# A change to a kernel

A Trainium2 kernel in raw Bass. Each change is traced through the code before it is run; then its result is given, and at the end why.

## The inputs

From the reference program:

~~~python
D_MODEL = 1024
BATCH = 1
SEQ = 256
DEPTH = 2
N_META = 16
Q_BLOCK = 128
ROPE_THETA = 500000.0
RMS_EPS = 1e-6
MLA_HEADS = 8
MLA_NOPE = 64
MLA_ROPE = 32
MLA_V = 64
MLA_Q_RANK = 384
MLA_KV_RANK = 256
DIFF_HEADS = 4
DIFF_DH = 64
DIFF_ROPE = DIFF_DH // 4
D_FF = -(-(8 * D_MODEL) // (3 * 256)) * 256
COL_Q_LAT = MLA_Q_RANK
COL_KV_LAT = MLA_KV_RANK
COL_K_ROPE = MLA_ROPE
COL_DIFF_Q = DIFF_HEADS * 2 * DIFF_DH
COL_DIFF_K = DIFF_HEADS * 2 * DIFF_DH
COL_DIFF_V = DIFF_HEADS * 2 * DIFF_DH
COL_GATE_A = D_MODEL
COL_GATE_B = D_MODEL
IN_COLS = COL_Q_LAT + COL_KV_LAT + COL_K_ROPE + COL_DIFF_Q + COL_DIFF_K + COL_DIFF_V + COL_GATE_A + COL_GATE_B
kernel_name = "hybrid_mla_diffattn_gated_block"
_drawn_inputs = setup_inputs
def setup_inputs(seed: int = 0) -> dict:
    key = jax.random.key(seed)
    ks = jax.random.split(key, 20)
    f32 = jnp.float32
    def w(k, shape, fan_in):
        return jax.random.normal(k, shape, f32) * (fan_in ** -0.5)
    def gain(k, shape):
        return 1.0 + 0.02 * jax.random.normal(k, shape, f32)
    return {
        "x": jax.random.normal(ks[0], (BATCH, SEQ, D_MODEL), f32),
        "meta_tokens": jax.random.normal(ks[1], (N_META, D_MODEL), f32),
        "norm_mix_pre": gain(ks[2], (DEPTH, D_MODEL)),
        "norm_mix_post": gain(ks[3], (DEPTH, D_MODEL)),
        "norm_ffn_pre": gain(ks[4], (DEPTH, D_MODEL)),
        "norm_ffn_post": gain(ks[5], (DEPTH, D_MODEL)),
        "w_in": w(ks[6], (DEPTH, D_MODEL, IN_COLS), D_MODEL),
        "mla_q_norm": gain(ks[7], (DEPTH, MLA_Q_RANK)),
        "mla_kv_norm": gain(ks[8], (DEPTH, MLA_KV_RANK)),
        "mla_w_uq": w(ks[9], (DEPTH, MLA_Q_RANK, MLA_HEADS * (MLA_NOPE + MLA_ROPE)), MLA_Q_RANK),
        "mla_w_ukv": w(ks[10], (DEPTH, MLA_KV_RANK, MLA_HEADS * (MLA_NOPE + MLA_V)), MLA_KV_RANK),
        "w_o_mla": w(ks[11], (DEPTH, MLA_HEADS * MLA_V, D_MODEL), MLA_HEADS * MLA_V),
        "diff_lambda": 0.1 * jax.random.normal(ks[12], (DEPTH, 4, DIFF_DH), f32),
        "diff_subln": gain(ks[13], (DEPTH, 2 * DIFF_DH)),
        "w_o_diff": w(ks[14], (DEPTH, DIFF_HEADS * 2 * DIFF_DH, D_MODEL), DIFF_HEADS * 2 * DIFF_DH),
        "w_out": w(ks[15], (DEPTH, D_MODEL, D_MODEL), D_MODEL),
        "w_gate_up": w(ks[16], (DEPTH, D_MODEL, 2 * D_FF), D_MODEL),
        "w_down": w(ks[17], (DEPTH, D_FF, D_MODEL), D_FF),
    }
def setup_inputs(seed=0):
    import zlib
    import numpy as np
    out = dict(_drawn_inputs(seed))
    spreads = {}
    factors = {'norm_ffn_post': 3.379,
     'mla_q_norm': 8.0,
     'mla_kv_norm': 7.302,
     'diff_lambda': 8.0,
     'diff_subln': 7.788}
    for name, (base, spread) in spreads.items():
        noise = np.random.default_rng([zlib.crc32(name.encode()), seed]).standard_normal(out[name].shape)
        drawn = base * np.exp(spread * noise) if base else spread * noise
        out[name] = __import__('jax').numpy.asarray(drawn.astype(out[name].dtype))
    for name, factor in factors.items():
        out[name] = (out[name] * factor).astype(out[name].dtype)
    return out
~~~

## The kernel

This version passes the check below. Parts that the changes do not touch are left out, as marked.

~~~python
import concourse.bass as bass
from concourse import mybir
from contextlib import ExitStack
import math
import numpy as np
P = 128
D_MODEL, SEQ, DEPTH, N_META = 1024, 256, 2, 16
TOK = SEQ + N_META
MLA_HEADS, NOPE, ROPE, MLA_V = 8, 64, 32, 64
Q_RANK, KV_RANK = 384, 256
DIFF_HEADS, DIFF_DH = 4, 64
DIFF_ROPE = DIFF_DH // 4
D_FF = -(-(8 * D_MODEL) // (3 * 256)) * 256
THETA, EPS = 500000.0, 1e-6
MLA_SCALE = 1.0 / math.sqrt(NOPE + ROPE)
DIFF_SCALE = 1.0 / math.sqrt(DIFF_DH)
# ... lines 17 to 20 left out
FC = D_FF // P
# ... lines 22 to 27 left out
RING, RAW, AHEAD, BANKS = 8, 4, 6, 4
# ... lines 29 to 48 left out
NORMS = 7
PRE_MIX, NQ, NKV, NDIFF, POST_MIX, PRE_FFN, POST_FFN = range(NORMS)
# ... lines 51 to 61 left out
G_MIXPRE, G_MIXPOST, G_FFNPRE, G_FFNPOST, G_Q, G_KV, G_SUB = 0, 8, 16, 24, 32, 35, 37
GAINS = 38
# ... lines 64 to 97 left out
        self.bank, self.before = [], []
# ... lines 99 to 124 left out
def build_trunk(nc: bass.Bass, xT, x_rows, first_weights, weights, lam_in, consts, gain_rows, out):
# ... lines 126 to 129 left out
    with ctx:
        base = -(-nc.sbuf_base // 32) * 32
        def place(at, tensors):
            made = []
            for name, shape, dt in tensors:
                size = int(np.prod(shape[1:])) * (2 if dt == bf16 else 4)
                made.append(nc.alloc_sbuf_tensor_at(name, shape, dt, offset=at))
                at += -(-size // 32) * 32
            return made, at
        (w_raw, w_hi, w_lo, x_sb, hh, hl, y, rstd_h, rstd_q, acc, sq, rc_d, rs_d, rc_q, rs_q,
         cst, identb, maskb, small, pm_room, tres), at = place(base, [
            ("w_raw", [P, RAW, SLOT], f32), ("w_hi", [P, RING, SLOT], f32r), ("w_lo", [P, RING, SLOT], f32r),
            ("x_sb", [P, GAIN_COLS + KC * TOK], f32), ("h_hi", [P, KC, TOK], f32r), ("h_lo", [P, KC, TOK], f32r),
            ("y", [P, KC, TOK], f32),
            ("rstd_h", [P, TOK], f32), ("rstd_q", [P, TOK], f32), ("acc", [P, 2, TOK], f32), ("sq", [P, 2, TOK], f32),
# ... lines 145 to 151 stand in the diff
        assert _ <= base + 4 * ((RAW + 2 * RING) * SLOT + GAIN_COLS + 4 * KC * TOK + 6 * TOK)
        key_rotary_slots = [plan.slot[l, "lat", 5] for l in range(DEPTH)]
        kr_low, kr_sum = pm_room[0:ROPE, 0, :], pm_room[64:96, 1, :]
        lat_tmp_at = at - 4 * 3 * TOK
        r = x_sb[:, GAIN_COLS:].rearrange("p (k t) -> p k t", k=KC)
        gain = x_sb[:, 0:DEPTH * GAINS].rearrange("p (l g) -> p l g", l=DEPTH)
        rstd_kv = tres
        att0 = at
        (q_t, dqk, v_tok, gates), at = place(att0, [
# ... lines 161 to 163 left out
        k_t = nc.alloc_sbuf_tensor_at("k_t", [P, MLA_HEADS, TOK], f32, offset=base + 4 * ((RAW + 2 * RING) * SLOT + GAIN_COLS + 3 * KC * TOK))
# ... lines 165 to 170 left out
        (am_hi, am_lo, od), _ = place(v_at, [("am_hi", [P, 4, TOK], f32r), ("am_lo", [P, 4, TOK], f32r),
                                             ("od", [P, DIFF_HEADS, TOK], f32)])
        assert _ <= at
        (b_t,), at = place(at, [("b_t", [P, 4, TOK], f32)])
        (pm,), _ = place(lat_tmp_at, [("pm", [16, 3, 256], f32)])
        (maskmb,), _ = place(gates_last_at, [("maskmb", [16, 256], bf16)])
        rot = {"dq": b_t, "dk": gates[:, 8:12, :], "uq": gates[:, 6:8, :]}
        q_rot = gates[:, 4:6, :]
        krope = dv_t[:, 0, :]
        (w_first,), _ = place(att0, [("w_first", [P, FIRST * SLOT], f32)])
        (x_tok, x_sq), _ = place(att0 + 4 * 16 * TOK, [("x_tok", [P, 3, D_MODEL], f32), ("x_sq", [P, 3, D_MODEL], f32)])
        dqk_at = att0 + 4 * MLA_HEADS * TOK
        (od_hi, od_lo), _ = place(dqk_at, [("od_hi", [P, 4, TOK], f32r), ("od_lo", [P, 4, TOK], f32r)])
# ... lines 184 to 191 stand in the diff
        (o_tok, o_sq), _ = place(base + 4 * ((RAW + 2 * RING) * SLOT + GAIN_COLS + KC * TOK), [("o_tok", [P, 2, D_MODEL], f32), ("o_sq", [P, 2, D_MODEL], f32)])
        assert _ <= base + 4 * ((RAW + 2 * RING) * SLOT + GAIN_COLS + 3 * KC * TOK)
        assert _ <= nc.sbuf_usable_end
        turned = y.rearrange("p k t -> p (k t)")[:, 0:KC * SEQ].rearrange("p (m j) -> p m j", j=32)
        turn = nc.dram_tensor("turn", (4 * 64, 8 * 4 * 32), f32).ap()
        ident = cst[:, 0:P]
# ... lines 198 to 200 left out
        eps = small[:, 0:1]
        ones = small[:, 1:2]
        neglam = small[:, 2:4]
        lam_e = small[:, 4:8]
        std = [small[:, 8 + 4 * i:12 + 4 * i] for i in range(2)]
        rec = [small[:, 20 + 4 * i:24 + 4 * i] for i in range(2)]
        mx = [small[:, 56 + 4 * i:60 + 4 * i] for i in range(2)]
        sm = [small[:, 64 + 4 * i:68 + 4 * i] for i in range(2)]
        mxm = small[0:16, 40:56]
        lamp = small[:, 76:80]
# ... lines 211 to 216 stand in the diff
        x_sum = small[:, 56:59]
        o_bias, o_std, o_rec = small[:, 12:14], small[:, 14:16], small[:, 16:18]
        od_sq = b_t.rearrange("p a b -> p (a b)")
        head_part, head_std, head_rec = (pm_room[:, 0, 64 * i:64 * i + 34] for i in range(3))
        lam_raw = gates.rearrange("p a b -> p (a b)")[:, 12 * TOK:12 * TOK + 4 * DEPTH * DIFF_DH]
        ps = [ctx.enter_context(nc.psum_tensor(f"bank{i}", [P, 512], f32)) for i in range(8)]
        def sem(name):
            return ctx.enter_context(nc.semaphore(name))
        piece_in = [sem(f"piece_in{q}") for q in range(len(PIECES))]
        rows_in, row_squared = sem("rows_in"), sem("row_squared")
        piece_hi, piece_lo = sem("piece_hi"), sem("piece_lo")
        raw_in = [sem(f"raw_in{i}") for i in range(RAW)]
        x_in = [sem(f"x_in{q}") for q in range(5)]
        id_in, tables_in, mask_in, lam_loaded, out_done = (sem(n) for n in ("id_in", "tables_in", "mask_in", "lam_loaded", "out_done"))
        hi_ready, lo_ready = sem("hi_ready"), sem("lo_ready")
        pe_done, tile_free, act_free = sem("pe_done"), sem("tile_free"), sem("act_free")
        dve_step = sem("dve_step")
        warm_ready, const_ready, lam_ready, lam_exp = sem("warm_ready"), sem("const_ready"), sem("lam_ready"), sem("lam_exp")
        sq_ready, sq_added = sem("sq_ready"), sem("sq_added")
        norm_sum, norm_std, norm_rec, norm_bc, norm_ready = (sem(n) for n in ("norm_sum", "norm_std", "norm_rec", "norm_bc", "norm_ready"))
# ... lines 237 to 242 stand in the diff
        v_ready, v_copied = sem("v_ready"), sem("v_copied")
        v_padded, probs_padded = sem("v_padded"), sem("probs_padded")
        meta_half, meta_scores, meta_shift, meta_exp = (sem(n) for n in ("meta_half", "meta_scores", "meta_shift", "meta_exp"))
        meta_probs, meta_pt, meta_copied, meta_placed = sem("meta_probs"), sem("meta_pt"), sem("meta_copied"), sem("meta_placed")
        probs_first = sem("probs_first")
        scores_ready, negmax_ready, exp_ready, probs_ready = (sem(n) for n in ("scores_ready", "negmax_ready", "exp_ready", "probs_ready"))
        pt_ready, pt_copied, pv_ready, out_hi, out_copied = (sem(n) for n in ("pt_ready", "pt_copied", "pv_ready", "out_hi", "out_copied"))
        eps_ready = sem("eps_ready")
        od_summed = sem("od_summed")
        od_squared, od_ready, od_hi_ready, od_lo_ready = sem("od_squared"), sem("od_ready"), sem("od_hi_ready"), sem("od_lo_ready")
        sig_ready, mix_ready, mix_hi, mix_lo = sem("sig_ready"), sem("mix_ready"), sem("mix_hi"), sem("mix_lo")
        gain_rows_in, r_turned, r_tok_ready = sem("gain_rows_in"), sem("r_turned"), sem("r_tok_ready")
        r_sent = sem("r_sent")
        o_done, o_summed, o_biased, o_rooted, o_scaled, o_inverse, o_ready = (
            sem(n) for n in ("o_done", "o_summed", "o_biased", "o_rooted", "o_scaled", "o_inverse", "o_ready"))
        silu_done, ff_prod, ff_hi_ready, ff_lo_ready = sem("silu_done"), sem("ff_prod"), sem("ff_hi_ready"), sem("ff_lo_ready")
# ... lines 259 to 266 left out
        def emptied(engine, t, more=0):
            by, count = plan.emptied[t]
            engine.wait_ge(act_free if by == "act" else tile_free, count + more)
# ... lines 270 to 281 left out
        def first_gain(b):
            g, l = nxt(b)
            return gain[:, l, g:g + 1]
# ... lines 285 to 287 left out
        def _(sp):
            def load(n, width, i=None, per=0):
# ... lines 290 to 292 left out
                src = weights[bass.ds(m * P, P), 0:width] if i is not None else weights[m * P:(m + 1) * P, 0:width]
                sp.dma_start(w_raw[:, n % RAW, 0:width], src).then_inc(raw_in[n % RAW], 16)
# ... lines 295 to 336 left out
        def _(act):
            def split(n, i=None, per=0):
# ... lines 339 to 342 left out
                if n >= RING:
                    act.wait_ge(pe_done, plan.slot_done[n - RING] + u)
                if i is None and n in key_rotary_slots:
                    raw, pair = key_rotary_weights(n)
                    act.activation(pair[:, :, 0:ROPE], raw, ACT.Copy).then_inc(hi_ready, 1)
                    return
                act.activation(w_hi[:, n % RING, :], w_raw[:, n % RAW, :], ACT.Copy).then_inc(hi_ready, 1)
            def square(K, c, src, t0):
                if c == 0:
                    if K >= 3:
                        act.wait_ge(norm_sum, K - 2)
                    dst = acc[:, K % 2, t0:]
                else:
                    if plan.sq_free[K, c]:
                        how, value = plan.sq_free[K, c]
                        act.wait_ge(sq_added if how == "add" else norm_sum, value)
                    dst = sq[:, plan.sq_place[K, c], t0:]
                act.activation(dst, src, ACT.Square).then_inc(sq_ready, 1)
            def latent_root(K, bank, width, t0):
# ... lines 362 to 365 left out
                for c in range(n):
                    mm = act.activation(std[K % 2][:, c:c + 1], ps[bank][:, c:c + 1], ACT.Sqrt, bias=eps_h[:, c + 3 - n:c + 4 - n], scale=1.0 / width)
                mm.then_inc(norm_std, 1)
            def latent_eps(K):
                act.wait_ge(norm_std, K + 1)
                act.activation(eps_h, std[K % 2][:, 0:len(CH)], ACT.Square, scale=math.sqrt(EPS)).then_inc(eps_ready, 1)
            def latent(l, i):
# ... lines 373 to 377 left out
                square(K, i if i < QC else i - QC, ps[bank_of(t)][:, c0:TOK], c0)
                act.activation(lat_hi[:, i, c0:], ps[bank_of(t)][:, c0:TOK], ACT.Copy,
                               scale=gain[:, l, G_Q + i:G_Q + i + 1]).then_inc(lat_ready_hi, 1)
            def root(K, bank, width, t0, heads=1, col=0):
                act.wait_ge(norm_sum, K)
                if K >= 2:
                    act.wait_ge(norm_rec, K - 1)
                n = heads * len(token_chunks(t0))
                act.activation(std[K % 2][:, 0:n], ps[bank][:, col:col + n], ACT.Sqrt, bias=eps, scale=1.0 / width).then_inc(norm_std, 1)
# ... lines 387 to 408 stand in the diff
            act.wait_ge(const_ready, 1)
            act.activation(idle_act, eps, ACT.Sqrt)
            def first_hi(*chunks):
                for c in chunks:
                    act.wait_ge(x_in[X_OF[c]], 16)
                    act.activation(hh[:, c, :], r[:, c, :], ACT.Copy, scale=gain[:, 0, G_MIXPRE + c:G_MIXPRE + c + 1]).then_inc(h_hi, 1)
            def piece_split(i):
                act.wait_ge(piece_in[i], 16)
                a, b = PIECES[i]
                ins = act.activation(w_hi[:, 0:FIRST, a * P:b * P], piece_of(w_first, a, b), ACT.Copy)
# ... lines 419 to 445 left out
            act.activation(std[0][:, 0:len(CH)], x_sum, ACT.Sqrt, bias=eps, scale=1.0 / D_MODEL).then_inc(norm_std, 1)
            latent_eps(PRE_MIX)
            latent(0, 4)
            for l in range(DEPTH):
                t0, K0 = T0(l), NORMS * l
                S = lambda name, i=0: plan.slot[l, name, i]
                TL = lambda name, i=0: plan.tile[l, name, i]
                for i in range(6):
# ... lines 454 to 457 left out
                    if i == (5 if l else 3):
                        act.wait_ge(pe_done, plan.tile_done[TL("lat") + 5])
                        act.activation(kr_low, ps[bank_of(TL("lat") + 5)][ROPE:2 * ROPE, 0:TOK], ACT.Copy).then_inc(kr_copied, 1)
# ... lines 461 to 493 left out
                def exps(u):
                    for m, (bank, e, s) in enumerate(maps_of(u)):
                        act.wait_ge(negmax_ready, MAPS * l + first_map(u) + m + 1)
                        for part, (a, b) in enumerate(((B0, B1), (A0, A1))):
                            scale = DIFF_SCALE if u < DIFF_HEADS else pscale[:, part:part + 1]
                            last = act.activation(e[:, a:b], ps[bank][:, a:b], ACT.Exp, bias=mx[u % 2][:, s + part:s + part + 1],
                                                  scale=scale, accum_out=sm[u % 2][:, s + part:s + part + 1])
# ... lines 501 to 602 left out
                def hi_ff(j, i=None):
                    p = 0 if i is None else 4 * i
                    act.wait_ge(ff_prod, FC * l + j + 1 + p)
                    dst = ff_hi[:, j, t0:] if i is None else ff_hi[:, bass.ds(4 * i + j, 1), t0:]
                    src = pbuf[:, j % 2, t0:] if i is None else pbuf[:, j % 2:j % 2 + 1, t0:]
                    act.activation(dst, src, ACT.Copy).then_inc(ff_hi_ready, 1)
# ... lines 609 to 637 left out
            for c in range(2):
# ... lines 639 to 644 left out
                act.activation(o_std[:, c:c + 1], o_sum[:, 2 * c + 1:2 * c + 2], ACT.Sqrt, bias=o_bias[:, c:c + 1], scale=1.0 / D_MODEL).then_inc(o_rooted, 1)
        @block.gpsimd
        def _(pool):
            def sum_squares(K, t0):
                for c in range(1, CHUNKS[K % NORMS] - (K in PE_ADDS)):
                    pool.wait_ge(sq_ready, plan.sq0[K] + c + 1)
                    if c > 1:
                        pool.wait_ge(sq_added, plan.add0[K] + c - 1)
# ... lines 653 to 660 stand in the diff
                else:
                    pool.wait_ge(rope_done, 4 * l + i)
                pool.wait_ge(rope_in, 4 * l + i + 1)
                pool.tensor_tensor(dst, dst, src, ALU.add).then_inc(rope_done, 1)
            def constants_cast():
                pool.wait_ge(id_in, 16)
# ... lines 667 to 671 left out
                pool.tensor_copy(maskmb[:, 128:256], stage[0:16, 1, 0:128]).then_inc(const_ready, 1)
            for l in range(DEPTH):
# ... lines 674 to 676 left out
                if l == 0:
                    constants_cast()
                    pool.wait_ge(const_ready, 2)
# ... lines 680 to 697 left out
                pool.wait_ge(norm_bc, K0 + NDIFF + 1)
                for d in range(DIFF_HEADS):
                    w = TOK - t0
                    pool.tensor_tensor(od[:, d, t0:], head_rstd[:, d * w:(d + 1) * w], od[:, d, t0:], ALU.mult).then_inc(od_ready, 1)
                for m in range(KC):
                    emptied(pool, plan.tile[l, "ob", m])
                    pool.tensor_tensor(gates[:, 8 + m, t0:], gates[:, 8 + m, t0:], gates[:, m, t0:], ALU.add).then_inc(mix_ready, 1)
# ... lines 705 to 707 left out
                def product(j, i=None):
# ... lines 709 to 715 left out
                    pool.tensor_tensor(pbuf[:, j % 2, t0:], sbuf_[:, j % 2, t0:], ubuf[:, j % 2, t0:], ALU.mult).then_inc(ff_prod, 1)
# ... lines 717 to 726 left out
        def _(dve):
            steps = [0]
            def step(ins):
                steps[0] += 1
                ins.then_inc(dve_step, 1)
                return steps[0]
            def after(v):
                dve.wait_ge(dve_step, v)
            def split(n, i=None, per=0):
# ... lines 736 to 739 left out
                if i is None and n in key_rotary_slots:
                    raw, pair = key_rotary_weights(n)
                    dve.tensor_tensor(pair[:, :, ROPE:], raw, pair[:, :, 0:ROPE].bitcast(f32), ALU.subtract).then_inc(lo_ready, 1)
                    return
                dve.tensor_tensor(w_lo[:, n % RING, :], w_raw[:, n % RAW, :], w_hi[:, n % RING, :].bitcast(f32),
                                  ALU.subtract).then_inc(lo_ready, 1)
            def recip(K, t0, heads=1):
                n = heads * len(token_chunks(t0))
                dve.wait_ge(norm_std, K + 1)
                if K >= 2:
                    dve.wait_ge(norm_bc, K - 1)
                dve.reciprocal(rec[K % 2][:, 0:n], std[K % 2][:, 0:n]).then_inc(norm_rec, 1)
            def take(K, bank, dst, t0):
                dve.wait_ge(norm_bc, K + 1)
                dve.tensor_copy(dst[:, t0:], ps[bank][:, 64 + t0:64 + TOK]).then_inc(norm_ready, 1)
            def evac(t, dst, factor, rows=slice(0, P), t0=0):
                dve.wait_ge(pe_done, plan.tile_done[t])
                dve.tensor_tensor(dst, ps[bank_of(t)][rows, t0:TOK], factor, ALU.mult).then_inc(tile_free, 1)
            def lo_part(b, c, g, l, t0):
                dve.wait_ge(h_hi, made_before(b, c) + 1)
                dve.scalar_tensor_tensor(out=hl[:, c, t0:], in0=r[:, c, t0:], scalar=gain[:, l, g + c:g + c + 1],
# ... lines 761 to 772 stand in the diff
                    ins = dve.scalar_tensor_tensor(out=parts[c % 2][:, t0:], in0=y[:, c, t0:], scalar=gain[:, lp, gp + c:gp + c + 1],
                                                   in1=ps[7][:, 64 + t0:64 + TOK], op0=ALU.mult, op1=ALU.mult)
                    if c < KC - 1:
                        made[c] = step(ins)
                    else:
                        ins.then_inc(norm_ready, 1)
                def add(c):
                    if c < KC - 1:
                        after(made[c])
                    else:
                        dve.wait_ge(norm_ready, K + 1)
                    dve.tensor_tensor(r[:, c, t0:], r[:, c, t0:], parts[c % 2][:, t0:], ALU.add).then_inc(r_ready, 1)
# ... lines 785 to 792 stand in the diff
                    add(c)
                lo_part(b, 0, *nxt(b), t0)
                lo_part(b, KC - 2, *nxt(b), t0)
                lo_part(b, KC - 1, *nxt(b), t0)
            def old_low(b):
                t0 = boundary_from(b)
                dve.wait_ge(old_hi_ready, b)
                dve.scalar_tensor_tensor(out=old_lo[:, t0:], in0=r[:, 0, t0:], scalar=first_gain(b),
                                         in1=old_hi[:, t0:].bitcast(f32), op0=ALU.mult, op1=ALU.subtract).then_inc(old_lo_ready, 1)
            dve.memset(x_sum, 0.0)
            dve.memset(eps, EPS).then_inc(const_ready, 1)
            dve.memset(ones, 1.0)
            dve.memset(identb[:, :], 0.0).then_inc(warm_ready, 1)
            def piece_split(i):
# ... lines 807 to 811 left out
                ins = dve.tensor_tensor(w_lo[:, 0:FIRST, a * P:b * P], piece_of(w_first, a, b), w_hi[:, 0:FIRST, a * P:b * P].bitcast(f32), ALU.subtract)
# ... lines 813 to 824 left out
            def latent_lo(l, i):
# ... lines 826 to 828 left out
                dve.scalar_tensor_tensor(out=lat_lo[:, i, c0:], in0=ps[bank_of(t)][:, c0:TOK], scalar=gain[:, l, G_Q + i:G_Q + i + 1],
                                         in1=lat_hi[:, i, c0:].bitcast(f32), op0=ALU.mult, op1=ALU.subtract).then_inc(tile_free, 1)
# ... lines 831 to 840 left out
            def lambda_sums():
                dve.wait_ge(lam_loaded, 16)
                emptied(dve, plan.tile[0, "ukv", MLA_HEADS - 1])
                pairs = lam_raw.rearrange("p (a two d) -> p a two d", a=2 * DEPTH, two=2)
                prod = tres[:, 0:256].rearrange("p (a d) -> p a d", a=2 * DEPTH)
                after(step(dve.tensor_tensor(prod, pairs[:, :, 0, :], pairs[:, :, 1, :], ALU.mult)))
                dve.reduce_sum(lamp, prod, AX.X).then_inc(lam_ready, 1)
            def lambdas():
                dve.wait_ge(lam_exp, 1)
                for l in range(DEPTH):
                    v = step(dve.tensor_tensor(neglam[:, l:l + 1], lam_e[:, 2 * l + 1:2 * l + 2], lam_e[:, 2 * l:2 * l + 1], ALU.subtract))
# ... lines 852 to 859 stand in the diff
                TL = lambda name, i=0: plan.tile[l, name, i]
                def rotary_factors():
                    for dst, tab in ((rc_d, cos_d), (rs_d, sin_d)):
                        step(dve.tensor_tensor(dst[:, :], rstd_h[:, :], tab, ALU.mult))
                    for dst, tab in ((rc_q, cos_m), (rs_q, sin_m)):
                        v = step(dve.tensor_tensor(dst[64:96, :], rstd_h[64:96, :], tab[64:96, :], ALU.mult))
                    after(v)
# ... lines 867 to 882 left out
                dve.tensor_tensor(kr_sum, ps[bank_of(t)][0:ROPE, 0:TOK], kr_low, ALU.add).then_inc(tile_free, 1)
# ... lines 884 to 888 left out
                def query_scales(K, n):
                    dve.wait_ge(norm_rec, K + 1)
                    col = rec[K % 2]
# ... lines 892 to 896 left out
                    dve.tensor_scalar(nscale, pscale[:, 0:2], -1.0, None, ALU.mult).then_inc(norm_ready, 1)
# ... lines 898 to 1094 left out
                def lo_ff(j, i=None):
# ... lines 1096 to 1098 left out
                    dve.tensor_tensor(ff_lo[:, at_j, t0:], pbuf[:, j % 2:j % 2 + 1, t0:], ff_hi[:, at_j, t0:].bitcast(f32),
                                      ALU.subtract).then_inc(ff_lo_ready, 1)
# ... lines 1101 to 1108 left out
                if l < DEPTH - 1:
# ... lines 1110 to 1116 left out
                    dve.wait_ge(norm_bc, K0 + POST_FFN + 1)
# ... lines 1118 to 1122 left out
            for c in range(2):
                halves = [slice(n * HALF, (n + 1) * HALF) for n in range(2)]
                for n, cols in enumerate(halves):
                    dve.wait_ge(o_summed, 2 * c + n + 1)
                    if n == 0:
                        dve.tensor_scalar(o_bias[:, c:c + 1], o_sum[:, 2 * c:2 * c + 1], 1.0 / D_MODEL, EPS, ALU.mult, ALU.add).then_inc(o_biased, 1)
                    dve.tensor_tensor(o_tok[:, c, cols], ps[4 + 2 * c + n][:, :], gain_bc[:, cols], ALU.mult).then_inc(o_scaled, 1)
# ... lines 1130 to 1133 left out
                for cols in halves:
                    dve.scalar_tensor_tensor(out=o_tok[:, c, cols], in0=o_tok[:, c, cols], scalar=o_rec[:, c:c + 1], in1=r_tok[:, c, cols],
                                             op0=ALU.mult, op1=ALU.add).then_inc(o_ready, 1)
        @block.tensor
        def _(pe):
            def slot_ready(n, i=None):
                pe.wait_ge(lo_ready, n + 1 + (0 if i is None else RING * i))
            def bank_free(t, i=None, per=0):
                if i is not None:
                    emptied(pe, t - BANKS, per * i)
                elif plan.before[t] is not None:
                    emptied(pe, plan.before[t])
            def block(t, n, at, width, hi, lo, t0, first, last, ahead=0):
                dst = ps[bank_of(t + ahead)][0:width, t0:TOK]
                wh, wl = (w[:, n % RING, at:at + width] for w in (w_hi, w_lo))
                pe.matmul(dst, wh, hi, start=first, stop=False)
                pe.matmul(dst, wh, lo, start=False, stop=False)
                return pe.matmul(dst, wl, hi, start=False, stop=last)
            def tile(t, n, at, width, src, t0, i=None, per=0, inside=None):
                bank_free(t, i, per)
                for k, (a, b) in enumerate(src):
                    if inside and k in inside:
# ... lines 1156 to 1172 stand in the diff
                def part(q, k, src, t0):
                    if b and k == 0:
                        return (new_hi, new_lo)[q][:, t0:]
                    return src[k][q]
                def part_ready(q, k):
                    if b and k == 0:
                        pe.wait_ge((new_hi_ready, new_lo_ready)[q], b)
                    else:
                        pe.wait_ge((hi_sem, lo_sem)[q], (made_before(b, k) if b else base + k) + 1)
                def low(k):
                    part_ready(1, k)
                    for t, n, src, t0 in tiles:
                        mm = pe.matmul(ps[bank_of(t)][:, t0:TOK], w_hi[:, n % RING, k * P:(k + 1) * P], part(1, k, src, t0),
                                       start=False, stop=k == KC - 1)
                        if k == KC - 1:
# ... lines 1188 to 1197 stand in the diff
            def start_tiles(src):
                for i, (a, b) in enumerate(PIECES):
                    for k in range(a, b):
                        pe.wait_ge(h_hi, k + 1)
                        if b == KC:
                            pe.wait_ge(hi_ready, FIRST)
                        else:
                            pe.wait_ge(piece_hi, i + 1)
                        for t in range(FIRST):
                            pe.matmul(ps[t][:, :TOK], w_hi[:, t, k * P:(k + 1) * P], src[k][0], start=k == 0, stop=False)
# ... lines 1208 to 1215 left out
                    for k in range(a, b):
                        for t in range(FIRST):
                            mm = pe.matmul(ps[t][:, :TOK], w_lo[:, t, k * P:(k + 1) * P], src[k][0], start=False, stop=k == KC - 1)
                            if k == KC - 1:
                                mm.then_inc(pe_done, 1)
            def key_rotary_tile(t, n, src):
                bank_free(t)
                pe.matmul(ps[bank_of(t)][0:2 * ROPE, 0:TOK], w_hi[:, n % RING, 0:2 * ROPE], src[0][0], start=True, stop=False)
                for k, (x_hi, x_lo) in enumerate(src):
                    at = 2 * ROPE * k
                    pe.matmul(ps[bank_of(t)][0:ROPE, 0:TOK], w_hi[:, n % RING, at:at + ROPE], x_lo, start=False, stop=False)
                    if k:
                        mm = pe.matmul(ps[bank_of(t)][0:2 * ROPE, 0:TOK], w_hi[:, n % RING, at:at + 2 * ROPE], x_hi, start=False, stop=k == KC - 1)
                mm.then_inc(pe_done, 1)
            def first_spread():
                pe.wait_ge(id_in, 16)
                pe.wait_ge(norm_rec, 1)
                for c, (a, _) in enumerate(CH):
                    mm = pe.transpose(ps[7][:, 64 + a:64 + a + P], rec[0][:, c:c + 1].to_broadcast([P, P]), ident)
                mm.then_inc(norm_bc, 1)
            def sums(a, bank, col, srcs, count=True, last_ready=None):
                chunks = token_chunks(a)
                for s, src in enumerate(srcs):
                    if s:
                        last_ready()
                    for c, (t_a, _) in enumerate(chunks):
                        last = s == len(srcs) - 1 and c == len(chunks) - 1
                        mm = pe.matmul(ps[bank][:, col + c:col + c + 1], src[:, t_a:t_a + P], ones, start=s == 0 and c == 0, stop=last)
                if count:
                    mm.then_inc(norm_sum, 1)
            def norm_sums(K, bank, t0):
                k = K % NORMS
                pe.wait_ge(sq_added, plan.add0[K] + CHUNKS[k] - 1 - (K in PE_ADDS))
                before = K - 1 if k == NKV else K
                if before > 0:
# ... lines 1251 to 1260 stand in the diff
                    pe.matmul(ps[6][:, 0:P], identb[:, :], identb[:, :], start=True, stop=True)
            def post_norm(K, b, tiles):
# ... lines 1263 to 1270 stand in the diff
            def h_from(a):
                return [(hh[:, k, a:], hl[:, k, a:]) for k in range(KC)]
            def latent_tiles(l):
                start = [T0(l) if q < QC else 0 for q in range(BANKS)]
                return [(plan.tile[l, "lat", q], plan.slot[l, "lat", q], h_from(a), a) for q, a in enumerate(start)]
            pe.wait_ge(warm_ready, 1)
            keep_clock(42)
            for l in range(DEPTH):
                t0, K0 = T0(l), NORMS * l
                S = lambda name, i=0: plan.slot[l, name, i]
                TL = lambda name, i=0: plan.tile[l, name, i]
# ... lines 1282 to 1319 left out
                def v_transposes(g):
# ... lines 1321 to 1328 left out
                    for c, (a, b) in enumerate(KEYS):
                        for s in range(4):
                            if g == 0:
                                mm = pe.transpose(ps[4 + c][0:b - a, s * P:(s + 1) * P], dv_t[:, s, a:b], ident)
                            else:
                                mm = pe.transpose(ps[4 + c][0:b - a, s * MLA_V:(s + 1) * MLA_V], kv_t[NOPE:, 4 * (g - 1) + s, a:b], ident[NOPE:, NOPE:])
# ... lines 1335 to 1345 left out
                def meta_rows():
# ... lines 1347 to 1349 left out
                    for m, (q, k) in enumerate(maps):
                        mm = pe.matmul(ps[7][0:16, 16 * m:16 * m + 16], q, k[:, 0:16], start=False, stop=m == 15)
# ... lines 1352 to 1355 left out
                def meta_transposes():
                    pe.wait_ge(meta_probs, 1)
                    for u in range(UNITS):
                        m = 8 + u if u < DIFF_HEADS else u - DIFF_HEADS
                        mm = pe.matmul(ps[7][0:16, 256 + 16 * u:272 + 16 * u], pm[:, 2, 16 * m:16 * m + 16], ident[0:16, 0:16],
# ... lines 1361 to 1381 left out
                def transposes(u):
# ... lines 1383 to 1389 left out
                    for end, src in ((T_A1 + 16, A0 + P), (T_A0 + P, A0), (T_B2 + 16, B0 + 2 * P), (T_B0 + P, B0), (T_B1 + P, B0 + P)):
                        if u < DIFF_HEADS and end == T_B2 + 16:
                            pe.wait_ge(probs_ready, UNITS * l + u + 1)
                        mm = pe.transpose(ps[6][:, end - P:end], e[:, src:src + P], ident)
                    mm.then_inc(pt_ready, 1)
                def pv(u):
# ... lines 1396 to 1404 left out
                    else:
                        col = P * (DIFF_HEADS + (u - DIFF_HEADS) // 2)
# ... lines 1407 to 1412 left out
                    for unit, a, b, col in parts:
                        mm = pe.matmul(ps[7][a:b, 256:TOK], v_tok[:, 2, col:col + b - a], pt[:, unit % 2, N_META + T_B2:], start=False, stop=True)
# ... lines 1415 to 1439 left out
                def first_output_tiles(src):
                    def chunk(m, k):
                        mm = block(TL("oa") + m, S("oa") + m // 2, (m % 2 * 4 + k) * P, P, *src[k], t0, k == 0, k == 3)
# ... lines 1443 to 1461 left out
                def two_half_tiles(st, src, chunk_ready):
# ... lines 1463 to 1465 left out
                    for k in range(4):
                        chunk_ready(k)
                        for m in range(2):
                            mm = block(TL(st) + m, S(st), (m * 4 + k) * P, P, *src[k], t0, k == 0, k == 3)
                            if k == 3:
                                mm.then_inc(pe_done, 1)
                src = [(am_hi[:, k, t0:], am_lo[:, k, t0:]) for k in range(4)]
# ... lines 1473 to 1477 left out
                src = [(od_hi[:, k, t0:], od_lo[:, k, t0:]) for k in range(4)]
# ... lines 1479 to 1488 left out
                tiles = [(gt + q, g0 + q, late, t0) for q in range(BANKS)]
# ... lines 1490 to 1501 left out
                for m in range(KC):
# ... lines 1503 to 1505 left out
                    for j, cnt in enumerate(DOWN_SPLIT):
                        n = d0 + 4 * m + j
                        slot_ready(n)
                        for q in range(cnt):
                            if m == 0:
                                pe.wait_ge(ff_lo_ready, FC * l + k + 1)
                            mm = block(t, n, q * P, P, ff_hi[:, k, t0:], ff_lo[:, k, t0:], t0, k == 0, k == FC - 1)
# ... lines 1513 to 1516 left out
            def part(k, c, n):
# ... lines 1518 to 1520 left out
                dst = ps[4 + 2 * c + n][:, :]
# ... lines 1522 to 1527 left out
            for k in range(FC - TAIL):
                slot_ready(d0 + k)
                pe.wait_ge(ff_lo_ready, FC * (DEPTH - 1) + k + 1)
                for c in range(2):
                    for n in range(2):
                        mm = part(k, c, n)
                mm.then_inc(pe_done, 1)
            for k in range(FC - TAIL, FC):
                slot_ready(d0 + k)
                pe.wait_ge(ff_lo_ready, FC * (DEPTH - 1) + k + 1)
                for n in range(2):
                    mm = part(k, 0, n)
                    if k == FC - 1:
                        mm.then_inc(o_done, 1)
            for n in range(2):
                for k in range(FC - TAIL, FC):
                    mm = part(k, 1, n)
# ... lines 1545 to 1578 left out
        S = lambda name, i=0: plan.slot[l, name, i]
# ... lines 1580 to 1612 left out
def kernel(x, meta_tokens, norm_mix_pre, norm_mix_post, norm_ffn_pre, norm_ffn_post, w_in, mla_q_norm,
# ... lines 1614 to 1636 left out
    ins = [nc.dram_tensor(k, v.shape, f32, kind="ExternalInput").ap() for k, v in arrays.items()]
# ... lines 1638 to 1641 left out
~~~

## The check

Each version is built for the chip and then run in the instruction-level simulator with its race detector on. The run must end, and the outputs must be finite and agree with the reference within bounds. A version can fail by a data race, a semaphore race, a deadlock, NaN or inf, wrong values, a read of memory that it has not written, or a refusal by the build. The simulator fills memory that was never written with NaN and refuses most reads of bytes that still belong to an earlier tile.

## Change 1, to the kernel above

~~~diff
--- before.py
+++ after.py
@@ -145,7 +145,7 @@
             ("rcos_d", [P, TOK], f32), ("rsin_d", [P, TOK], f32), ("rcos_q", [P, TOK], f32),
             ("rsin_q", [P, TOK], f32),
             ("cst", [P, C_ALL - 512 + 128], f32), ("identb", [P, P], bf16), ("maskb", [P, P], bf16),
-            ("small", [P, 80], f32), ("pm_room", [P, 2, TOK], f32),
+            ("small", [P, 84], f32), ("pm_room", [P, 2, TOK], f32),
             ("tres", [P, TOK], f32)])
         (head_rstd,), _ = place(base + 4 * ((RAW + 2 * RING) * SLOT + GAIN_COLS + 4 * KC * TOK + 6 * TOK), [("head_rstd", [P, DIFF_HEADS * TOK], f32)])
         (e_second,), _ = place(base + 4 * ((RAW + 2 * RING) * SLOT + GAIN_COLS + 4 * KC * TOK + 2 * TOK), [("e_second", [P, 2, A1], f32)])
@@ -184,8 +184,8 @@
         (ff_hi, ff_lo, gbuf, ubuf, sbuf_, pbuf), _ = place(att0, [
             ("ff_hi", [P, FC, TOK], f32r), ("ff_lo", [P, FC, TOK], f32r), ("gbuf", [P, 2, TOK], f32),
             ("ubuf", [P, 2, TOK], f32), ("sbuf", [P, 2, TOK], f32), ("pbuf", [P, 2, TOK], f32)])
-        (old_hi, old_lo, new_hi, new_lo, new), _end = place(att0 + 4 * 2 * FC * TOK, [
-            ("old_hi", [P, TOK], f32r), ("old_lo", [P, TOK], f32r), ("new_hi", [P, TOK], f32r), ("new_lo", [P, TOK], f32r), ("new", [P, TOK], f32)])
+        (old_hi, old_lo, new_hi, new_lo, new, y_first, first_part, root_inv), _end = place(att0 + 4 * 2 * FC * TOK, [
+            ("old_hi", [P, TOK], f32r), ("old_lo", [P, TOK], f32r), ("new_hi", [P, TOK], f32r), ("new_lo", [P, TOK], f32r), ("new", [P, TOK], f32), ("y_first", [P, TOK], f32), ("first_part", [P, TOK], f32), ("root_inv", [P, TOK], f32)])
         assert _end <= _
         (gain_bc, r_tok), _ = place(_, [("gain_bc", [P, D_MODEL], f32), ("r_tok", [P, 2, D_MODEL], f32)])
         assert _ <= nc.sbuf_usable_end
@@ -211,6 +211,7 @@
         idle = small[:, 74:75]
         idle_act = small[:, 75:76]
         gsub = small[:, 72:74]
+        both_gains = small[:, 80:83]
         pscale, nscale = small[:, 32:35], small[:, 36:38]
         eps_h = small[:, 28:31]
         o_sum = small[:, 8:12]
@@ -237,6 +238,8 @@
         r_ready, h_hi, h_lo = sem("r_ready"), sem("h_hi_ready"), sem("h_lo_ready")
         old_hi_ready, old_lo_ready, new_ready, new_hi_ready, new_lo_ready, r_first_ready = (
             sem(n) for n in ("old_hi_ready", "old_lo_ready", "new_ready", "new_hi_ready", "new_lo_ready", "r_first_ready"))
+        gains_ready, y_first_ready, first_part_ready, root_copied, second_spread = (
+            sem(n) for n in ("gains_ready", "y_first_ready", "first_part_ready", "root_copied", "second_spread"))
         lat_ready_hi = sem("lat_hi_ready")
         rope_in, rope_done, kr_ready, kr_copied = sem("rope_in"), sem("rope_done"), sem("kr_ready"), sem("kr_copied")
         k_copied, q_placed = sem("k_copied"), sem("q_placed")
@@ -387,22 +390,27 @@
             def old_high(b):
                 t0 = boundary_from(b)
                 act.activation(old_hi[:, t0:], r[:, 0, t0:], ACT.Copy, scale=first_gain(b)).then_inc(old_hi_ready, 1)
+                if b == 1:
+                    act.wait_ge(gains_ready, 1)
+                act.activation(y_first[:, t0:], y[:, 0, t0:], ACT.Copy, scale=both_gains[:, b - 1:b]).then_inc(y_first_ready, 1)
             def boundary(b, K, g, l):
                 t0 = boundary_from(b)
                 def high(c):
                     act.activation(hh[:, c, t0:], r[:, c, t0:], ACT.Copy, scale=gain[:, l, g + c:g + c + 1]).then_inc(h_hi, 1)
-                act.wait_ge(new_ready, b)
-                act.activation(new_hi[:, t0:], new[:, t0:], ACT.Copy, scale=first_gain(b)).then_inc(new_hi_ready, 1)
+                act.wait_ge(second_spread, b)
+                act.activation(root_inv[:, t0:], ps[6][:, 64 + t0:64 + TOK], ACT.Copy).then_inc(root_copied, 1)
                 for c in CHUNK_ORDER:
                     if c == 0:
                         high(0)
                         continue
                     act.wait_ge(r_ready, (KC - 1) * (b - 1) + c)
                     high(c)
-                    if c == 1:
+                    if c == 3:
                         act.wait_ge(r_first_ready, b)
-                        square(K, 0, r[:, 0, t0:], t0)
-                    square(K, c, r[:, c, t0:], t0)
+                        for d in range(4):
+                            square(K, d, r[:, d, t0:], t0)
+                    if c > 3:
+                        square(K, c, r[:, c, t0:], t0)
             for i, (a, b) in enumerate(PIECES[0:2]):
                 ws = slice(FIRST * P * a, FIRST * P * b)
                 act.dma_start(w_first[:, ws], first_weights[:, ws]).then_inc(piece_in[i], 16)
@@ -653,8 +661,13 @@
                     pool.tensor_tensor(acc[:, K % 2, t0:], acc[:, K % 2, t0:], sq[:, plan.sq_place[K, c], t0:], ALU.add).then_inc(sq_added, 1)
             def first_add(b):
                 t0 = boundary_from(b)
+                pool.wait_ge(root_copied, b)
+                pool.tensor_tensor(new[:, t0:], y_first[:, t0:], root_inv[:, t0:], ALU.mult).then_inc(new_ready, 1)
                 pool.wait_ge(new_ready, b)
-                pool.tensor_tensor(r[:, 0, t0:], r[:, 0, t0:], new[:, t0:], ALU.add).then_inc(r_first_ready, 1)
+                pool.wait_ge(new_hi_ready, b)
+                pool.tensor_tensor(new_lo[:, t0:], new[:, t0:], new_hi[:, t0:].bitcast(f32), ALU.subtract).then_inc(new_lo_ready, 1)
+                pool.wait_ge(first_part_ready, b)
+                pool.tensor_tensor(r[:, 0, t0:], r[:, 0, t0:], first_part[:, t0:], ALU.add).then_inc(r_first_ready, 1)
             def rope_add(l, i, dst, src):
                 if i == 0:
                     pool.wait_ge(sq_added, plan.add0[NORMS * l + NKV] + KVC - 1)
@@ -761,12 +774,11 @@
                                          in1=hh[:, c, t0:].bitcast(f32), op0=ALU.mult, op1=ALU.subtract).then_inc(h_lo, 1)
             def residual(b, K, gp, lp, t0):
                 parts, made = (tres, rstd_q), {}
-                dve.scalar_tensor_tensor(out=new[:, t0:], in0=y[:, 0, t0:], scalar=gain[:, lp, gp:gp + 1],
-                                         in1=ps[7][:, 64 + t0:64 + TOK], op0=ALU.mult, op1=ALU.mult).then_inc(new_ready, 1)
-                def new_low():
-                    dve.wait_ge(new_hi_ready, b)
-                    dve.scalar_tensor_tensor(out=new_lo[:, t0:], in0=new[:, t0:], scalar=first_gain(b),
-                                             in1=new_hi[:, t0:].bitcast(f32), op0=ALU.mult, op1=ALU.subtract).then_inc(new_lo_ready, 1)
+                dve.wait_ge(y_first_ready, b)
+                dve.tensor_tensor(new_hi[:, t0:], y_first[:, t0:], ps[7][:, 64 + t0:64 + TOK], ALU.mult).then_inc(new_hi_ready, 1)
+                def first_product():
+                    dve.scalar_tensor_tensor(out=first_part[:, t0:], in0=y[:, 0, t0:], scalar=gain[:, lp, gp:gp + 1],
+                                             in1=ps[7][:, 64 + t0:64 + TOK], op0=ALU.mult, op1=ALU.mult).then_inc(first_part_ready, 1)
                 def product(c):
                     if c >= 3:
                         dve.wait_ge(r_ready, (KC - 1) * (b - 1) + c - 2)
@@ -785,8 +797,8 @@
                 product(1)
                 add(1)
                 product(2)
-                new_low()
                 add(2)
+                first_product()
                 for c in range(3, KC):
                     product(c)
                     lo_part(b, c - 2, *nxt(b), t0)
@@ -852,8 +864,11 @@
                     after(v)
                     step(dve.tensor_scalar(neglam[:, l:l + 1], neglam[:, l:l + 1], LAM_INIT[l], None, ALU.subtract))
                     step(dve.tensor_scalar(gsub[:, l:l + 1], gain[:, l, G_SUB:G_SUB + 1], 1.0 - LAM_INIT[l], None, ALU.mult))
+                for b in range(1, 2 * DEPTH):
+                    l, g = (b - 1) // 2, G_MIXPOST if b % 2 else G_FFNPOST
+                    step(dve.tensor_tensor(both_gains[:, b - 1:b], gain[:, l, g:g + 1], first_gain(b), ALU.mult))
                 after(steps[0])
-                dve.memset(idle, 0.0).then_inc(const_ready, 1)
+                dve.memset(idle, 0.0).then_inc(gains_ready, 1)
             for l in range(DEPTH):
                 t0, K0 = T0(l), NORMS * l
                 S = lambda name, i=0: plan.slot[l, name, i]
@@ -1156,17 +1171,20 @@
                         inside[k]()
                     mm = block(t, n, at + k * width, width, a, b, t0, k == 0, k == len(src) - 1, ahead=0 if i is None else per)
                 mm.then_inc(pe_done, 1)
-            def old_part(b, tiles):
+            def old_part(b, tiles, start=True):
                 pe.wait_ge(old_lo_ready, b)
                 slot_ready(tiles[-1][1])
                 for t, n, _, t0 in tiles:
-                    bank_free(t)
+                    if start:
+                        bank_free(t)
                     dst = ps[bank_of(t)][:, t0:TOK]
-                    pe.matmul(dst, w_hi[:, n % RING, 0:P], old_hi[:, t0:], start=True, stop=False)
+                    pe.matmul(dst, w_hi[:, n % RING, 0:P], old_hi[:, t0:], start=start, stop=False)
                     pe.matmul(dst, w_lo[:, n % RING, 0:P], old_hi[:, t0:], start=False, stop=False)
                     pe.matmul(dst, w_hi[:, n % RING, 0:P], old_lo[:, t0:], start=False, stop=False)
             def first_tiles(tiles, ready, b=0):
-                if not b:
+                if b:
+                    bank_free(tiles[3][0])
+                else:
                     slot_ready(tiles[-1][1])
                     bank_free(max((t for t, *_ in tiles), key=lambda t: -1 if plan.before[t] is None else plan.before[t]))
                 hi_sem, lo_sem, base = ready
@@ -1188,10 +1206,12 @@
                             mm.then_inc(pe_done, 1)
                 for k in range(KC):
                     part_ready(0, k)
-                    for t, n, src, t0 in tiles:
+                    for i, (t, n, src, t0) in enumerate(tiles):
                         for q, w in enumerate((w_hi, w_lo)):
                             pe.matmul(ps[bank_of(t)][:, t0:TOK], w[:, n % RING, k * P:(k + 1) * P], part(0, k, src, t0),
-                                      start=not b and k == 0 and q == 0, stop=False)
+                                      start=k == 0 and q == 0 and (not b or i == 3), stop=False)
+                    if b and k == 0:
+                        old_part(b, tiles[3:], start=False)
                     if k:
                         low(k - 1)
                 low(KC - 1)
@@ -1251,10 +1271,12 @@
                     pe.wait_ge(norm_ready, before)
                 parts = [acc[:, K % 2, :]] + ([sq[:, plan.sq_place[K, CHUNKS[k] - 1], :]] if K in PE_ADDS else [])
                 sums(t0, bank, 0, parts, last_ready=lambda: pe.wait_ge(sq_ready, plan.sq0[K] + CHUNKS[k]))
-            def spread(K, bank, t0, col=0, count=True):
+            def spread(K, bank, t0, col=0, count=True, to=None):
                 for c, (a, _) in enumerate(token_chunks(t0)):
                     mm = pe.transpose(ps[bank][:, 64 + a:64 + a + P], rec[K % 2][:, col + c:col + c + 1].to_broadcast([P, P]), ident)
-                if count:
+                if to is not None:
+                    mm.then_inc(to, 1)
+                elif count:
                     mm.then_inc(norm_bc, int(count))
             def keep_clock(n):
                 for _ in range(n):
@@ -1263,8 +1285,8 @@
                 norm_sums(K, 7, t0)
                 old_part(b, tiles[:2])
                 norm_spread(K, 7, t0)
-                old_part(b, tiles[2:])
-                keep_clock(8)
+                spread(K, 6, t0, to=second_spread)
+                old_part(b, tiles[2:3])
             def norm_spread(K, bank, t0):
                 pe.wait_ge(norm_rec, K + 1)
                 spread(K, bank, t0)
~~~

### Trace

1. The hunks in order.
 - `small` grows from 80 to 84 columns.
 - `y_first`, `first_part` and `root_inv` join the group at `att0 + 4 * 2 * FC * TOK`.
 - `both_gains` is columns 80 to 82 of `small`; five semaphores are added.
 - ACT: `old_high` also writes `y_first`. `boundary` copies bank 6 to `root_inv`, and the squares of chunks 0 to 3 move behind `high(3)`.
 - Pool: `first_add` makes `new`, `new_lo` and the sum into `r[:, 0]`.
 - DVE: `residual` makes `new_hi` directly, and `first_part` after `add(2)`. `lambdas` fills `both_gains`; the `idle` memset increments `gains_ready` instead of `const_ready`.
 - PE: tile 3's old part moves into `first_tiles`; a second spread goes to bank 6; `keep_clock(8)` leaves `post_norm`.

2. Space. 80 columns are 320 bytes and 84 are 336, padded to 352, so later addresses move by 32 bytes. `lat_tmp_at` is taken from `at`, so it moves too. The fixed areas at `base + ...` precede `small` or come from earlier sizes. The overlay group is 8 × TOK floats, and `gbuf`, `ubuf`, `sbuf_`, `pbuf` are also 8 × TOK: 8 × 272 × 4 = 8704 bytes each. `_end <= _` holds with equality. The final total cannot be formed, and growth is small.

3. Overlays: `old_*` is `gbuf`, `new_hi/new_lo` is `ubuf`, `new/y_first` is `sbuf_`, `first_part/root_inv` is `pbuf`. Could a write at b=2 hit a live `pbuf`? PE waits `ff_lo_ready` for all FC chunks before the down tiles finish, and both new writes follow norm work on those tiles. Could the FFN after b=1 overwrite `new` early? Its gate tiles need `new_lo_ready`, which Pool raises after reading `new`. `first_part` is read by Pool before it raises `r_first_ready`, and `pbuf` is next written by Pool, behind `sum_squares`, whose waits on ACT's squares follow that semaphore. At b=1 the group also lies over attention storage whose exact offsets are partly left out; `y_first` needs `y[:, 0]`, produced after the attention outputs.

4. `both_gains` by hand: b=1 gives l=0, MIXPOST; b=2 gives l=0, FFNPOST; b=3 gives l=1, MIXPOST, each times `first_gain(b)`. The columns are 0, 1, 2 of three. `after(steps[0])` precedes the memset that raises `gains_ready` to 1. ACT waits for 1 at b=1 and stays ahead of that for b=2, 3. All writes are finished before the reads.

5. Does some wait need the lost `const_ready` increment? Printed increments are the `eps` memset and the cast, total 2; printed waits are 1 on ACT and 2 on Pool. No printed wait asks for 3. Left-out lines could; they are unchanged by the diff.

6. Arithmetic. Before, `new_hi` was ACT's rounding of `new * first_gain`. Now `y_first = y0 * gpost * gnext`, DVE writes `new_hi = y_first * ps7` as f32r, Pool forms the full product in `new`, and `new_lo = new - new_hi`. Hi plus lo is again the scaled product up to fp32 rounding. `root_inv` is a copy of the same `rec` spread, so both engines multiply by the same number. The residual uses `first_part`, unscaled by the next gain, as it must.

7. Pool's legality and order: its operands are all SBUF, bank 6 having been copied by ACT, so the Trainium skill's PSUM page (no PSUM access for GpSimd) is kept. `new` is reread after `new_ready >= b`, one increment per boundary. `y_first` was written by ACT before `root_copied` on the same FIFO. `r[:, 0]` is changed after `first_part_ready`; DVE issued `first_part` after `old_low`'s place, and ACT's `old_hi` read precedes `y_first_ready`.

8. Is `y[:, 0]` written when ACT reads it in `old_high`? The call site is left out, as is the evacuation. On the printed lines it cannot be decided; ACT must have squared the post-norm chunks at that boundary, but whether before this call is unseen.

9. ACT `boundary`: is there a cycle? `high(3)` needs `r_ready` 3; DVE reaches `add(3)` after `lo_part(b, 1)`, which needs `high(1)`, already issued. `first_product` follows `add(2)` and waits on nothing from ACT's squares. Pool then needs `root_copied` and `new_hi_ready`, both early. `r_first_ready` arrives, and squares 0, 1, 2, 3 issue with Pool in `sum_squares`, freeing `sq`. The increment order 0, 1, 2, 3, 4... is the old one. `high(0)` must come after the wait: DVE's `lo_part` order is 1..5, 0, 6, 7, and its `h_hi` counts follow the same order, so chunk 0 lies behind 3.

10. Bank 6. PE's `spread(K, 6, ...)` writes columns 64 to 335 where `keep_clock`, a little later, behind `old_part(b, tiles[2:])`, wrote 0 to 127 without a wait of its own, so the bank likely had no outstanding reader at this point. ACT reads after `second_spread >= b`. PE next works in tile banks and bank 7. A later attention transpose into bank 6 depends on `new_lo_ready`, hence on `root_copied`. DVE reads bank 7 meanwhile, another bank. No collision appears.

11. `rec[K % 2]` is read by the second spread after `norm_bc` was raised. Could `recip(K + 2)` overwrite it? It waits `norm_std`, which follows PE's later `norm_sum`; the skill's TensorE page says matmuls complete in program order, so the second spread is finished.

12. Tile 3. In `first_tiles(b)`, `bank_free(tiles[3][0])` comes first. At k=0, i=0..2 use start=False and i=3, q=0 uses start=True, then w_lo adds, then `old_part(..., start=False)` adds three products. Each term appears once; no second start clears the bank. But what covers w slot n3 before its first read? `slot_ready(tiles[-1][1])` inside `old_part(tiles[3:])` comes after the k=0 matmuls; `post_norm` waited only for tile 2's slot.

13. Following it: PE waits `new_hi_ready >= b`, raised by DVE in `residual`. DVE is strict FIFO, and the passing code elsewhere signals only the last of several instructions, as in the `latent_root` loop for ACT. If DVE's `split(n3)` is issued before `residual`, the signal covers w_lo, and through its `hi_ready` wait w_hi. No split stands inside the printed `residual`; the old parts of tiles 0 and 1 run before `norm_spread`, which needs their splits before it, and for tile 3 that is only likely. The exact call line is left out. This remains the thinnest protection.

14. Weighing. Steps 5, 8 and 13 each hang on left-out lines, and none shows a certain fault. The riskiest new access is tile 3's weight read at k=0; `part_ready(0, 0)`, waiting `new_hi_ready`, closes it if the splits precede `residual`. The forecast is a pass, with a data race on those weight slots or on `y[:, 0]` as the alternative.

Verdict before the run: it passes the check (chance of passing: 70 in 100).

### Result

The version passed the check. It also gave the right result on a Trainium2 chip.

## Why change 1 passed

A near version failed with a data race:

~~~text
PsumBankConflict: PSUM bank conflict (core 0): DVE READ(bank7) and the earlier Activation READ(bank7) both use PSUM bank 7, partitions 0-31, and nothing orders them: the earlier instruction is Activation instruction #214 and engine DVE is only synchronized with Activation instructions through #213.
Prior Instruction I-890 : ACT Activation wait:S[norm_bc]>=5 out=[dt.float32@root_inv_108_set:[[272, 128], [1, 272]]] in=[dt.float32@bank7_set+64:[[512, 128], [1, 272]], 0, 1, 0] func=ActivationFunctionType.Copy  update:S[root_copied]++1
[cut]
~~~

From that version to this one (the hunks that bear on the fault; 2 others are left out):

~~~diff
--- before.py
+++ after.py
@@ -239,6 +239,6 @@
         old_hi_ready, old_lo_ready, new_ready, new_hi_ready, new_lo_ready, r_first_ready = (
             sem(n) for n in ("old_hi_ready", "old_lo_ready", "new_ready", "new_hi_ready", "new_lo_ready", "r_first_ready"))
-        gains_ready, y_first_ready, first_part_ready, root_copied = (
-            sem(n) for n in ("gains_ready", "y_first_ready", "first_part_ready", "root_copied"))
+        gains_ready, y_first_ready, first_part_ready, root_copied, second_spread = (
+            sem(n) for n in ("gains_ready", "y_first_ready", "first_part_ready", "root_copied", "second_spread"))
         lat_ready_hi = sem("lat_hi_ready")
         rope_in, rope_done, kr_ready, kr_copied = sem("rope_in"), sem("rope_done"), sem("kr_ready"), sem("kr_copied")
@@ -398,7 +398,6 @@
                 def high(c):
                     act.activation(hh[:, c, t0:], r[:, c, t0:], ACT.Copy, scale=gain[:, l, g + c:g + c + 1]).then_inc(h_hi, 1)
-                norm = NORMS * ((b - 1) // 2) + (POST_MIX if b % 2 else POST_FFN)
-                act.wait_ge(norm_bc, norm + 1)
-                act.activation(root_inv[:, t0:], ps[7][:, 64 + t0:64 + TOK], ACT.Copy).then_inc(root_copied, 1)
+                act.wait_ge(second_spread, b)
+                act.activation(root_inv[:, t0:], ps[6][:, 64 + t0:64 + TOK], ACT.Copy).then_inc(root_copied, 1)
                 for c in CHUNK_ORDER:
                     if c == 0:
@@ -1268,8 +1272,10 @@
                 parts = [acc[:, K % 2, :]] + ([sq[:, plan.sq_place[K, CHUNKS[k] - 1], :]] if K in PE_ADDS else [])
                 sums(t0, bank, 0, parts, last_ready=lambda: pe.wait_ge(sq_ready, plan.sq0[K] + CHUNKS[k]))
-            def spread(K, bank, t0, col=0, count=True):
+            def spread(K, bank, t0, col=0, count=True, to=None):
                 for c, (a, _) in enumerate(token_chunks(t0)):
                     mm = pe.transpose(ps[bank][:, 64 + a:64 + a + P], rec[K % 2][:, col + c:col + c + 1].to_broadcast([P, P]), ident)
-                if count:
+                if to is not None:
+                    mm.then_inc(to, 1)
+                elif count:
                     mm.then_inc(norm_bc, int(count))
             def keep_clock(n):
@@ -1280,5 +1286,6 @@
                 old_part(b, tiles[:2])
                 norm_spread(K, 7, t0)
-                old_part(b, tiles[2:])
+                spread(K, 6, t0, to=second_spread)
+                old_part(b, tiles[2:3])
             def norm_spread(K, bank, t0):
                 pe.wait_ge(norm_rec, K + 1)
~~~

The easiest place to break is the copy into `root_inv`. ACT makes it while DVE forms `new_hi` and later products from `ps[7][:, 64 + t0:64 + TOK]`.

In the near version ACT waited `norm_bc` and copied from `ps[7]`. The message shows that wait at 5, which is `NORMS * 0 + POST_MIX + 1`, so b=1. DVE read bank 7 in the same span, and nothing ordered the two reads. The exact DVE instruction is not named; likely it is the `new_hi` product. The deciding rule is that two engines may not access one PSUM bank in the same partitions unordered, reads included. The message and the Trainium skill's PSUM page both state it.

Here `spread(K, 6, t0, to=second_spread)` writes the same `rec` columns into bank 6. ACT waits `second_spread` for b and reads `ps[6]`, while DVE keeps bank 7.

PE's write is ordered before ACT's read by that semaphore. The `keep_clock(8)` that would write bank 6 next is gone from `post_norm`. PE's later way past the boundary runs through `new_lo_ready`, which Pool raises only after `root_copied`. The simulator and the chip both passed.

The trace in hindsight. The forecast was right. Step 10 decided it: ACT reads bank 6 after `second_spread`, DVE reads bank 7, and reuse of bank 6 lies behind `root_copied`. It names "another bank", which is exactly what the near version lacked. Steps 5, 8 and 13 rested on left-out lines, and so did step 9's place for chunk 0, since `CHUNK_ORDER` is not printed. The pass settles, for the simulated program, the lost `const_ready` increment, the read of `y[:, 0]` in `old_high`, and the weights of tile 3 at k=0. Which unseen line covers those weights stays unshown. The final weighing ranked them above the bank separation, the risk that the near version met.

To carry over. When a change gives a second engine its own read of a PSUM result, check whether the first engine reads that bank in the same 32-partition quadrant in the same span: read against read also conflicts, so it needs an ordering or a copy in another bank or quadrant, whose earlier and later users must then be traced.
